# A change to a kernel

A Trainium2 kernel in raw Bass. Each change is traced through the code before it is run; then its result is given, and at the end why.

## The inputs

From the reference program:

~~~python
D_MODEL = 1024
BATCH = 1
SEQ = 512
DEPTH = 2
N_EVEN = (DEPTH + 1) // 2
N_ODD = DEPTH // 2
GDN_HEAD_DIM = 128
GDN_WIDTH = D_MODEL // 2
GDN_HEADS = GDN_WIDTH // GDN_HEAD_DIM
CONV_K = 4
CHUNK = 64
S5_WIDTH = D_MODEL - GDN_WIDTH
S5_GROUP = 16
S5_GROUPS = S5_WIDTH // S5_GROUP
S5_STATE = 64
SB_HEAD_DIM = 128
SB_HEADS = D_MODEL // SB_HEAD_DIM
QBLOCK = 128
FFN_HIDDEN = -(-8 * D_MODEL // (3 * 256)) * 256
EVEN_IN = 4 * GDN_WIDTH + 2 * GDN_HEADS + S5_WIDTH
NORM_EPS = 1e-6
kernel_name = "hybrid_gdn_s5_stickbreak_adaln"
~~~

The reference program's inputs, by name, type and shape:

~~~text
x: float32 [1, 512, 1024]
c: float32 [1, 1024]
ada_w: float32 [2, 1024, 6144]
ada_b: float32 [2, 6144]
norm_mix_w: float32 [2, 1024]
norm_ffn_w: float32 [2, 1024]
ffn_w_in: float32 [2, 1024, 5632]
ffn_w_out: float32 [2, 2816, 1024]
hy_w_in: float32 [1, 1024, 2568]
hy_conv_w: float32 [1, 4, 1536]
hy_a_log: float32 [1, 4]
hy_dt_bias: float32 [1, 4]
hy_head_norm_w: float32 [1, 128]
s5_lam_re: float32 [1, 32, 64]
s5_lam_im: float32 [1, 32, 64]
s5_log_dt: float32 [1, 32]
s5_b_re: float32 [1, 32, 64, 16]
s5_b_im: float32 [1, 32, 64, 16]
s5_c_re: float32 [1, 32, 16, 64]
s5_c_im: float32 [1, 32, 16, 64]
s5_d: float32 [1, 512]
s5_glu_w: float32 [1, 512, 512]
s5_glu_b: float32 [1, 512]
hy_w_out: float32 [1, 1024, 1024]
sb_w_in: float32 [1, 1024, 3072]
sb_w_out: float32 [1, 1024, 1024]
final_norm_w: float32 [1024]
~~~

## The kernel

This version passes the check below. Parts that the changes do not touch are left out, as marked.

~~~python
from contextlib import ExitStack
import numpy as np
import concourse.bass as bass
from concourse import mybir
F32 = mybir.dt.float32
F32R = mybir.dt.float32r
I32 = mybir.dt.int32
ALU = mybir.AluOpType
ACT = mybir.ActivationFunctionType
AX = mybir.AxisListType
P = 128
T = 512
D = 1024
KT = D // P
TT = T // P
F = 2816
# ... lines 17 to 20 left out
G, GH, GP = 32, 16, 64
PAIRS = G // 2
SC = 8
# ... lines 24 to 34 stand in the diff
              ("u", "w"), ("s0",), ("ws1",), ("s1",), ("ws2",), ("s2",), ("ws3",)]
GDN_AT = {}
for _stage in GDN_STAGES:
# ... lines 38 to 50 left out
def trunk(nc, x, c, ada_w, ada_b, norm_mix_w, norm_ffn_w, ffn_w_in, ffn_w_out, hy_w_in, hy_conv_w,
# ... lines 52 to 55 left out
    with ctx:
        base = -(-nc.sbuf_base // 64) * 64
        def at(name, offset, shape, dt=F32):
            return nc.alloc_sbuf_tensor_at(name, shape, dt, offset=base + round(offset * KB))
        h = at("h", 0, [P, KT, T])
        raw = [at(f"raw{s}", 16 + 8 * s, [P, 2048]) for s in range(2)]
        whi = [at(f"whi{s}", 32 + 8 * s, [P, 2048], F32R) for s in range(2)]
        wlo = [at(f"wlo{s}", 48 + 8 * s, [P, 2048], F32R) for s in range(2)]
        hn_hi = at("hn_hi", 64, [P, KT, T], F32R)
        hn_lo = at("hn_lo", 80, [P, KT, T], F32R)
# ... lines 66 to 71 stand in the diff
        norm_fold = at("norm_fold", 180.5, [P, KT + 1, 16])
        x_tok = at("x_tok", 64, [P, TT, D])
        x_sq = at("x_sq", 154, [P, TT, D])
        x_n = at("x_n", 120, [P, KT, T])
# ... lines 76 to 135 left out
        ones_r, tril_r = at("ones_r", 117, [P, P], F32R), at("tril_r", 117.5, [P, P], F32R)
        ident_r, below_r = at("ident_r", 118, [P, P], F32R), at("below_r", 118.5, [P, P], F32R)
        out_tok = at("out_tok", 64, [P, TT, D])
# ... lines 139 to 143 left out
        ident, ones, triu, tril, below = (small(n, [P, P])
                                          for n in ("ident", "ones", "triu", "tril", "below"))
        bd_lower = small("bd_lower", [P, P])
        level = [small(f"level{i}", [P, P]) for i in range(3)]
        tmp = [small(f"tmp{i}", [P, T]) for i in range(2)]
        S = at("S", 194.5, [P, NH, P])
        sq = small("sq", [P, T])
        skip = at("skip", 194.5, [GH, G, GH])
        sq_sum = small("sq_sum", [P, T])
# ... lines 153 to 155 left out
        vb = small("vb", [P, 93])
        ada_bias = small("ada_bias", [P, 96])
        mod = small("mod", [P, 96])
        c_col, c_act = small("c_col", [P, 8]), small("c_act", [P, 8])
        n_scale = small("n_scale", [P, KT])
        cst = small("cst", [P, 2])
        shift_bias = small("shift_bias", [P, 2])
# ... lines 163 to 184 left out
        root_row = diag[:, :, :].rearrange("p c i -> p (c i)")
# ... lines 186 to 191 left out
        CONV, NMIX, NFFN, NFIN, GLUB, HNW = 0, 48, 64, 80, 88, 92
        banks = ctx.enter_context(nc.psum_tensor("banks", [P, 8, T], F32))
        bank = [banks[:, i, :] for i in range(8)]
        flat = banks[:, :, :].rearrange("p b t -> p (b t)")
# ... lines 196 to 199 left out
        raw_in = [sem(f"raw{s}_loaded") for s in range(2)]
        hi_done, lo_done = sem("weights_hi_done"), sem("weights_lo_done")
        block_done, block_free = sem("block_done"), sem("block_free")
# ... lines 203 to 206 left out
        vec_t, vec_ready, c_ready = sem("vectors_turned"), sem("vectors_ready"), sem("c_ready_then_mod_folded")
        x_t, x_done = sem("x_turned"), sem("x_copied")
        xn_tok, xn_t, xn_done = sem("x_normed"), sem("x_normed_turned"), sem("x_normed_copied")
        ada0_ld = [sem(f"ada0_loaded{s}") for s in range(2)]
        first_ld = [sem(f"ada_first{g}_loaded") for g in range(8)]
        ba_rows, ba_copied = sem("ba_rows_summed"), sem("ba_rows_and_decay_rates")
        ada1_ld = [sem(f"ada1_loaded{s}") for s in range(2)]
        gate_ld = [sem(f"ada_gate{s}_loaded") for s in range(2)]
# ... lines 215 to 217 left out
        ada_used, mod_sum, mod_done = sem("ada_tiles_used"), sem("mod_summed"), sem("mod_ready")
# ... lines 219 to 222 left out
        pair_steps = sem("shift_products_and_first_pair")
        h_scaled, hi_norm, hn_done = sem("h_scaled"), sem("hn_hi_done"), sem("hn_done")
# ... lines 225 to 255 left out
        gate_act, up_mul, ff_hi_done = (sem(n) for n in (
            "gate_silu", "gate_times_up", "hidden_hi"))
# ... lines 258 to 262 left out
        sb_abs, cons_r = sem("sb_abs"), sem("rounded_constants")
# ... lines 264 to 266 left out
        fin_t, fin_copied, out_sem = sem("output_turned"), sem("output_copied"), sem("output_stored")
# ... lines 268 to 275 left out
        def pair_value(n, two):
            return 3 * n - 1 + two + n // 3
# ... lines 278 to 288 left out
        def carries():
            return tuple(q_pw[:, part, 0:7, :].rearrange("p s i -> p i s").unsqueeze(2)
                         .to_broadcast([P, PAIRS, 7, 7]) for part in range(2))
        def e_of(hd):
            return e_7 if hd == 7 else e_b
        def bc(ap, n):
# ... lines 295 to 300 stand in the diff
            def load_slot(n, s, views, first=False):
                if not first:
                    sp.wait_ge(lo_done, n - 1)
                for dst, src in views:
                    sp.dma_start(dst, src).then_inc(raw_in[s], 16)
            def cols(wt, col, k=KT, width=256):
                def views(s):
                    half = k // 2
                    dst = raw[s][:, 0:k * width].rearrange("p (k m) -> p k m", k=k)
                    src = wt[:, bass.ds(col, width)].rearrange("(k p) m -> p k m", p=P)
                    return [(dst[:, 0:half, :], src[:, 0:half, :]), (dst[:, half:k, :], src[:, half:k, :])]
                return views
# ... lines 313 to 426 left out
            with sp.Fori(0, 2) as i:
                for pair in range(2):
                    for kind in range(3):
                        s = (3 * pair + kind) % 2
                        load_slot(54 + 6 * i + 3 * pair + kind, s,
                                  cols(sb_w_in[0], kind * D + 256 * pair + 512 * i)(s))
            early, late = sb_w_out[0][0:6 * P, :], sb_w_out[0][6 * P:8 * P, :]
            with sp.Fori(0, 2) as i:
# ... lines 435 to 441 stand in the diff
                else:
                    sp.wait_ge(tok_act, 1)
                sp.dma_start(out[0].rearrange("(t p) d -> p t d", p=P)[:, t, :],
                             out_tok[:, t, :]).then_inc(out_sem, 16)
            sp.wait_ge(out_sem, 16 * TT)
        @block.tensor
        def _(pe):
            def pass3(o, lh, ll, rh, rl, first, last):
                pe.matmul(o, lh, rh, start=first, stop=False)
                pe.matmul(o, lh, rl, start=False, stop=False)
                return pe.matmul(o, ll, rh, start=False, stop=last)
            def gemm(b, s, j, rhs_hi, rhs_lo, k_tiles=KT, width=256, units=1, last_tile=None, between=None):
                mh = whi[s][:, 0:k_tiles * width].rearrange("p (k m) -> p k m", k=k_tiles)
                ml = wlo[s][:, 0:k_tiles * width].rearrange("p (k m) -> p k m", k=k_tiles)
# ... lines 456 to 464 left out
            def slot_ready(n):
                pe.wait_ge(lo_done, n + 1)
# ... lines 467 to 487 left out
            def halves(w_):
                return w_[:, :].rearrange("p (k two m) -> p k two m", k=KT, two=2)
# ... lines 490 to 879 left out
            def to_tokens(k):
                pe.wait_ge(h_scaled, 8 * 4 + k + 1)
                if k >= 2:
                    pe.wait_ge(fin_copied, k - 1)
                for t in range(TT):
                    last = pe.transpose(bank[4 + k % 2][:, t * P:(t + 1) * P],
                                        tmp[k % 2][:, t * P:(t + 1) * P], ident[:, :])
                last.then_inc(fin_t, 1)
# ... lines 888 to 890 left out
            def late_parts(b, half):
                def at_tile(k):
                    if k == 1:
                        folded_parts(b, 6 + 3 * half, 3, 3 + half)
                return at_tile
            def ffn(layer, slot, unit, n):
                for half, n_f in enumerate(HALVES):
                    def hidden_blocks(i, s, between=None, normed=0):
                        slot_ready(slot + 2 * i + s)
                        for two in range(2):
# ... lines 901 to 903 left out
                            else:
                                pe.wait_ge(block_free, unit + 4 * i + r - 3)
                            mh, ml = halves(whi[(slot + s) % 2]), halves(wlo[(slot + s) % 2])
                            for k in range(KT):
                                last = pass3(bank[r][:, :], mh[:, k, two, :], ml[:, k, two, :],
                                             hn_hi[:, k, :], hn_lo[:, k, :], k == 0, k == KT - 1)
                                if between is not None and two == 1 and k < KT - 1:
# ... lines 911 to 924 stand in the diff
                        with pe.Fori(0, n_f // 2) as i:
# ... lines 926 to 954 stand in the diff
                            gemm(s, (slot + s) % 2, 0, ff_hi, ff_lo, n_f, P, units=2,
                                 last_tile=unit if s == 0 else None)
                    slot, unit = slot + 8, unit + 16
            ffn(0, 16, B_FF0, 1)
            pe.wait_ge(cons_r, 1)
            def project(p_, m):
# ... lines 961 to 966 left out
                mh = whi[s][:, :].rearrange("p (k m) -> p k m", k=KT)
# ... lines 968 to 1089 left out
            values(7)
            first_heads(6)
            first_heads(7)
# ... lines 1093 to 1099 stand in the diff
        def _(act):
            count = [0]
            def step(ins):
                count[0] += 1
                ins.then_inc(act_step, 1)
                act.wait_ge(act_step, count[0])
# ... lines 1106 to 1109 left out
            def scaled(n, m):
                if m == 0:
                    act.wait_ge(factors, scale_value(n))
                act.activation(scaled_hi[n][:, m, :], h[:, m, :], ACT.Copy, scale=n_scale[:, m:m + 1])\
                   .then_inc(sc_hi_done, 1)
# ... lines 1115 to 1175 left out
            def hi(n, s, width=2048, first=False):
                act.wait_ge(raw_in[s], raw_value(n))
                if not first:
                    act.wait_ge(block_done, 2 * (n - 1))
                act.activation(whi[s][:, 0:width], raw[s][:, 0:width], ACT.Copy).then_inc(hi_done, 1)
            def hi_at(n0, i, per, s, width=2048):
                act.wait_ge(raw_in[s], 32 * (n0 // 2 + 1) + 16 * per * i)
                act.wait_ge(block_done, 2 * (n0 - 1) + 2 * per * i)
                act.activation(whi[s][:, 0:width], raw[s][:, 0:width], ACT.Copy).then_inc(hi_done, 1)
            def raw_value(n):
# ... lines 1186 to 1192 stand in the diff
                    norm_root(n)
                hi(slot + 1, (slot + 1) % 2)
                if n < 3:
# ... lines 1196 to 1206 left out
            def square(value, n, m, i=None):
                at_ = m if i is None else m + 4 * i
                act.wait_ge(block_free, value)
                act.wait_ge(sq_added, 8 * n + at_)
                act.activation(sq[:, :], h[:, at_, :], ACT.Square).then_inc(sq_done, 1)
# ... lines 1212 to 1379 left out
            def ffn(layer, slot, unit, n):
                act.preload_act_table(ACT.Silu)
                hidden = FT * layer
                for half, n_f in enumerate(HALVES):
                    def hidden_tiles(i, first=False):
                        for s in range(2):
# ... lines 1386 to 1396 left out
                            act.wait_ge(up_mul, m + 1)
                            act.activation(ff_hi[:, 2 * i + s, :], value[:, :], ACT.Copy)\
                               .then_inc(ff_hi_done, 1)
                    if half == 0:
                        hidden_tiles(0, True)
# ... lines 1402 to 1433 stand in the diff
            def projected(p_, m):
                kind, j, n = m // 2, m % 2, 2 * (p_ % 2)
                act.wait_ge(block_done, B_SB + 6 * p_ + m + 1)
# ... lines 1437 to 1521 left out
            for m in range(KT):
                if m < 4:
                    act.wait_ge(out_added, m + 1)
                else:
                    act.wait_ge(block_free, B_OUT1 + 6 + m - 3)
                act.wait_ge(sq_added, 8 * 3 + max(m - 1, 0) + 1)
                act.activation(sq_two[m % 2][:, :], h[:, m, :], ACT.Square).then_inc(sq_done, 1)
                if m > 1:
                    scaled(3, m - 2)
# ... lines 1531 to 1537 stand in the diff
        @block.vector
        def _(dve):
            count = [0]
            def step(ins):
                count[0] += 1
                ins.then_inc(dve_step, 1)
                dve.wait_ge(dve_step, count[0])
            TTO, TS, STT = dve.tensor_tensor, dve.tensor_scalar, dve.scalar_tensor_tensor
            MUL, ADD, SUB, MAX, MIN = ALU.mult, ALU.add, ALU.subtract, ALU.max, ALU.min
# ... lines 1547 to 1577 left out
            def fold(acc, part=0, parts=1):
                for n in range(parts):
                    last = dve.tensor_reduce(mod_fold[:, 32 * (part + n):32 * (part + n) + 32],
                                             acc[:, n * D:(n + 1) * D].rearrange("p (j a) -> p j a", a=32),
                                             AX.X, ADD, apply_transpose=True)
                return last
# ... lines 1584 to 1606 left out
            def mod_parts(n, part, parts=2):
                dve.wait_ge(mod_sum, n + 1)
                c_ = slice(8 * part, 8 * (part + parts))
                b = (0, 0, 7, 5, 4)[n]
                TTO(mod[:, c_], bank[b][:, c_], ada_bias[:, c_], ADD).then_inc(mod_done, 1)
# ... lines 1612 to 1619 left out
            def lo(n, s, width=2048):
                dve.wait_ge(hi_done, n + 1)
                TTO(wlo[s][:, 0:width], raw[s][:, 0:width], whi[s][:, 0:width].bitcast(F32), SUB)\
                    .then_inc(lo_done, 1)
            def norm_scale(n, scale_w, shift):
                dve.wait_ge(mod_done, (1, 2, 4, 5)[n])
                STT(n_scale[:, :], mod[:, shift + 8:shift + 16], 1.0, vb[:, scale_w:scale_w + 8],
                    ADD, MUL).then_inc(factors, 1)
            def scaled_lo_of(n, m):
                dve.wait_ge(sc_hi_done, 8 * (n - 1) + m + 1)
                STT(scaled_lo[n][:, m, :], h[:, m, :], n_scale[:, m:m + 1], scaled_hi[n][:, m, :].bitcast(F32),
                    MUL, SUB).then_inc(sc_done, 1)
# ... lines 1632 to 1645 left out
            def root_spread(n):
                dve.wait_ge(sd_done, root_value(n))
                step(dve.reciprocal(rstd[:, :], rstd[:, :]))
                for c_ in range(TT):
                    TS(diag[:, c_, :], ident[:, :], rstd[:, c_:c_ + 1], None, MUL).then_inc(factors, 1)
            def normed(n, k):
# ... lines 1652 to 1662 stand in the diff
            def late_norm(n, shift, slot, unit, banks_of, scale):
                root_spread(n)
                lo(slot + 1, (slot + 1) % 2)
# ... lines 1666 to 2010 left out
            def residual(value, b, gate, m, units=1):
                dve.wait_ge(block_done, value)
                STT(h[:, m, :], bank[b], mod[:, bass.ds(gate + m, 1)], h[:, m, :], MUL, ADD)\
                    .then_inc(block_free, units)
# ... lines 2015 to 2028 left out
            norm_scale(1, NFFN, 24)
            residual_blocks(B_OUT0, 12, 1, 16, (4, 5, 6, 7, 0, 1, 2, 3))
            late_norm(1, 24, 16, B_FF0, (0, 1), 1.0)
# ... lines 2032 to 2041 stand in the diff
                            value = tmp[1]
                            if first and s == 0:
                                value = sq_sum
                                dve.wait_ge(pair_steps, pair_value(n, 1))
                                dve.wait_ge(gate_act, m + 1)
# ... lines 2047 to 2059 left out
                            if with_gate:
                                for t in range(2 + 3 * s, 5 + 3 * s):
                                    ada0_tile(5, t)
                                if s == 1:
                                    dve.wait_ge(ada_used, 32)
                                    fold(gate_acc).then_inc(c_ready, 1)
                            if ada_i is not None:
                                dve.wait_ge(ada1_ld[s], 64 * half + 16 * ada_i)
                                dve.wait_ge(ada_used, 30 + 8 * half + s + 2 * ada_i)
                                STT(ada1_acc[:, :], ada1_in[s][:, :], c_act[:, bass.ds(ada_i * 2 + (s - 2), 1)],
# ... lines 2070 to 2126 stand in the diff
            late_norm(2, 48, 54, B_SB, PROJECT_BANKS, float(P) ** -0.5)
            dve.wait_ge(block_free, B_SB + 2)
            sums_cleared()
# ... lines 2130 to 2212 left out
            for m in range(KT):
# ... lines 2214 to 2222 left out
                if m == 0:
                    dve.wait_ge(pair_steps, RAW_71_READ)
                    lo(71, 1)
                if 4 <= m < 7:
                    scaled_lo_of(3, m - 4)
# ... lines 2228 to 2234 stand in the diff
            dve.wait_ge(fin_copied, KT)
            for t in range(3):
                TS(out_tok[:, t, :], out_tok[:, t, :], rstd[:, t:t + 1], None, MUL).then_inc(tok_dve, 1)
        @block.gpsimd
        def _(pool):
            count = [0]
            def step(ins):
                count[0] += 1
                ins.then_inc(pool_step, 1)
                pool.wait_ge(pool_step, count[0])
            MUL, ADD, SUB = ALU.mult, ALU.add, ALU.subtract
# ... lines 2246 to 2414 left out
~~~

## The check

Each version is built for the chip and then run in the instruction-level simulator with its race detector on. The run must end, and the outputs must be finite and agree with the reference within bounds. A version can fail by a data race, a semaphore race, a deadlock, NaN or inf, wrong values, a read of memory that it has not written, or a refusal by the build. The simulator fills memory that was never written with NaN and refuses most reads of bytes that still belong to an earlier tile. The race detector takes semaphore waits and drains, with what follows from them, as order. Queue order serves between TensorE's matmuls and transposes, except in the row-tile case below; on another engine it does not order a compute instruction's write after an earlier compute instruction's read, whatever the distance. It also counts as data races, when nothing orders them, two engines on one PSUM bank and 32-partition quadrant, reads included; two matmuls from different row tiles of one tiling mode into one bank and quadrant; and two Pool instructions in which different Q7 cores both read or both write the same 16 partitions, the cores being counted from each operand's start partition. A wait on an engine's compute instruction covers its earlier compute instructions. Most reads of SBUF or PSUM bytes last written under another tensor's name are refused, padding included.

## Change 1, to the kernel above

~~~diff
--- before.py
+++ after.py
@@ -24,11 +24,21 @@
 NC = T // SC
 HALVES = (12, 10)
 FT = sum(HALVES)
+PLAIN = 4
+T_AT = (0, 2, 1, 3)
+THIRDS = (8, 8, 6)
+IN_SLOT = (71, 87, 103)
+OUT_SLOT = tuple(a + b for a, b in zip(IN_SLOT, THIRDS))
+FIRST_Q = (0, 4, 12)
+LAST_Q = tuple(sum(THIRDS[:t + 1]) - PLAIN - 1 for t in range(3))
 B_U, B_QKV, B_Z, B_GLU, B_OUT0, B_FF0 = 0, 4, 16, 20, 24, 32
 FF_UNITS = 2 * (HALVES[0] + HALVES[1]) + 2 * 16
 B_SB = B_FF0 + FF_UNITS
 B_OUT1 = B_SB + 24
 B_FF1 = B_OUT1 + 10
+OUT_UNIT = tuple(B_FF1 + 2 * PLAIN + 16 * t for t in range(3))
+Q_SLOT = [IN_SLOT[t] + (PLAIN if t == 0 else 0) + q - FIRST_Q[t]
+          for t in range(3) for q in range(FIRST_Q[t], LAST_Q[t] + 1)]
 GDN_STAGES = [("gr",), ("kt", "vt"), ("lt",), ("at",), ("l",),
               ("d2", "d2t"), ("x1",), ("d4", "d4t"), ("x2",), ("d8t",), ("x3",), ("xt",),
               ("z0",), ("xc0",), ("xtc0",), ("z1",), ("xc1",), ("xtc1",), ("z2",), ("xtc2",),
@@ -66,6 +76,13 @@
         gs_hi, gs_lo = at("gs_hi", 116, [P, KT, T], F32R), at("gs_lo", 162, [P, KT, T], F32R)
         ff_hi = at("ff_hi", 96, [P, 12, T], F32R)
         ff_lo = at("ff_lo", 120, [P, 12, T], F32R)
+        ff1_hi, ff1_lo = at("ff1_hi", 96, [P, 8, T], F32R), at("ff1_lo", 112, [P, 8, T], F32R)
+        t_hi, t_lo = at("t_hi", 128, [P, 4, 4, 256], F32R), at("t_lo", 144, [P, 4, 4, 256], F32R)
+        t_full = at("t_full", 144, [P, 4, 4, 256])
+        sum_full = [at(f"sum_full{s}", o, [P, 3, 512]) for s, o in enumerate((166, 182))]
+        hn_full = at("hn_full", 160, [P, KT, T])
+        sum_hi = [at(f"sum_hi{s}", o, [P, 3, 512], F32R) for s, o in enumerate((160, 172))]
+        sum_lo = [at(f"sum_lo{s}", o, [P, 3, 512], F32R) for s, o in enumerate((166, 182))]
         ada1_in = [at(f"ada1_in{s}", 144 + 12 * s, [P, 3072]) for s in range(2)]
         ada1_acc = at("ada1_acc", 168, [P, 3072])
         qk_fold = at("qk_fold", 177.625, [P, 64])
@@ -295,6 +312,27 @@
             return ap.unsqueeze(2).to_broadcast([P, ap.shape[1], n])
         def perm(ap):
             return ap.rearrange("p (c j) -> p j c", j=SC)
+        gate_sum, hidden_new = first_ld[0], first_ld[1]
+        w_sums, sum_hi_done, sum_lo_done, seven, copied = first_ld[3:8]
+        t_shifted, t_summed, t_hi_done, t_done = gate_ld[0], gate_ld[1], ada0_ld[0], ada0_ld[1]
+        def after_first(n):
+            return 48 + n
+        def after_two(n):
+            return 16 + n
+        def after_ada(n):
+            return 144 + n
+        def quarters(w_):
+            return w_[:, :].rearrange("p (q k m) -> p q k m", q=4, k=4)
+        def slot_left(eng, n):
+            if n in Q_SLOT:
+                eng.wait_ge(seven, after_two(7 * Q_SLOT.index(n) + 7))
+            elif n < IN_SLOT[0] + PLAIN:
+                eng.wait_ge(block_done, B_FF1 + 2 * (n - IN_SLOT[0] + 1))
+            else:
+                t = max(t for t in range(3) if OUT_SLOT[t] <= n)
+                eng.wait_ge(block_done, OUT_UNIT[t] + 2 * (n - OUT_SLOT[t] + 1))
+        gate_bank, up_bank = (bank[4], bank[6]), (bank[5], bank[7])
+        first_terms, last_terms = sq, root_row
         block = ctx.enter_context(nc.Block())
         @block.sync
         def _(sp):
@@ -435,7 +473,26 @@
                 for s in range(2):
                     load_slot(66 + 2 * i + s, s, cols(early, 512 * i + 256 * s, k=6)(s))
             load_slot(70, 0, cols(late, 0, k=2, width=1024)(0))
-            ffn(1, 71)
+            def hidden_slot(n, tile):
+                b = n % 2
+                sp.wait_ge(lo_done, n - 1)
+                if n in Q_SLOT:
+                    dst = raw[b][:, :].rearrange("p (two k m) -> p k two m", k=KT, two=2)
+                else:
+                    dst = raw[b][:, :].rearrange("p (k two m) -> p k two m", k=KT, two=2)
+                for two in range(2):
+                    src = ffn_w_in[1][:, bass.ds(two * F + tile * P, P)]
+                    sp.dma_start(dst[:, :, two, :], src.rearrange("(k p) m -> p k m", p=P))\
+                      .then_inc(raw_in[b], 16)
+            tile = 0
+            for t, n_in in enumerate(THIRDS):
+                for j in range(n_in):
+                    hidden_slot(IN_SLOT[t] + j, tile + j)
+                rows = ffn_w_out[1][tile * P:(tile + n_in) * P, :]
+                for m in range(KT):
+                    n = OUT_SLOT[t] + m
+                    load_slot(n, n % 2, cols(rows, P * m, k=n_in, width=P)(n % 2))
+                tile += n_in
             for t in range(TT):
                 if t < 3:
                     sp.wait_ge(tok_dve, t + 1)
@@ -911,14 +968,13 @@
                                     between(k)
                             last.then_inc(block_done, 1)
                     if half == 0:
-                        first_pair(slot, unit, n, (0, 1), sums_at=2, rows_at=3 + layer)
+                        first_pair(slot, unit, n, (0, 1), sums_at=2, rows_at=3)
                         as_tiles_come(slot + 1, unit + 2, n, (2, 3), halves)
                         hidden_blocks(1, 0, normed=pair_value(n, 1))
                         hidden_blocks(1, 1)
-                        if layer == 0:
-                            hidden_blocks(2, 0)
-                            hidden_blocks(2, 1, gate_part)
-                        with pe.Fori(3 - layer, n_f // 2) as i:
+                        hidden_blocks(2, 0)
+                        hidden_blocks(2, 1, gate_part)
+                        with pe.Fori(3, n_f // 2) as i:
                             for s in range(2):
                                 hidden_blocks(i, s)
                     else:
@@ -926,29 +982,16 @@
                             for s in range(2):
                                 hidden_blocks(i, s)
                     slot, unit = slot + n_f, unit + 2 * n_f
-                    if layer == 1 and half == 1:
-                        for m in range(KT):
-                            s = m % 4
-                            slot_ready(slot + m)
-                            pe.wait_ge(block_free, unit + 2 * m - 3)
-                            gemm(s, (slot + m) % 2, 0, ff_hi, ff_lo, n_f, P, units=2,
-                                 last_tile=unit if m == 0 else None)
-                            if m > 0:
-                                to_tokens(m - 1)
-                        return
-                    first = 0
-                    if layer == 0:
-                        for m in range(3):
-                            slot_ready(slot + m)
-                            pe.wait_ge(block_free, unit + 2 * m - 3)
-                            gemm(m, (slot + m) % 2, 0, ff_hi, ff_lo, n_f, P, units=2,
-                                 last_tile=unit if m == 0 else None,
-                                 between=late_parts(5 - half, half) if m == 2 else None)
-                        slot_ready(slot + 3)
-                        pe.wait_ge(block_free, unit + 3)
-                        gemm(3, (slot + 3) % 2, 0, ff_hi, ff_lo, n_f, P, units=2)
-                        first = 1
-                    with pe.Fori(first, 2) as i:
+                    for m in range(3):
+                        slot_ready(slot + m)
+                        pe.wait_ge(block_free, unit + 2 * m - 3)
+                        gemm(m, (slot + m) % 2, 0, ff_hi, ff_lo, n_f, P, units=2,
+                             last_tile=unit if m == 0 else None,
+                             between=late_parts(5 - half, half) if m == 2 else None)
+                    slot_ready(slot + 3)
+                    pe.wait_ge(block_free, unit + 3)
+                    gemm(3, (slot + 3) % 2, 0, ff_hi, ff_lo, n_f, P, units=2)
+                    with pe.Fori(1, 2) as i:
                         for s in range(4):
                             slot_ready(slot + 4 * i + s)
                             pe.wait_ge(block_free, unit + 8 * i + 2 * s - 3)
@@ -1093,7 +1136,77 @@
             pe.wait_ge(sbo_done, 8)
             for m in range(KT):
                 last_heads(m)
-            ffn(1, 71, B_FF1, 3)
+            def plain_slot(j):
+                n, unit = IN_SLOT[0] + j, B_FF1 + 2 * j
+                slot_ready(n)
+                mh, ml = halves(whi[n % 2]), halves(wlo[n % 2])
+                for two in range(2):
+                    if j == 2:
+                        pe.wait_ge(pair_steps, pair_value(3, 1))
+                    else:
+                        pe.wait_ge(block_free, unit + two - 3)
+                    for k in range(KT):
+                        last = pass3(bank[2 * (j % 2) + two][:, :], mh[:, k, two, :], ml[:, k, two, :],
+                                     hn_hi[:, k, :], hn_lo[:, k, :], k == 0, k == KT - 1)
+                    last.then_inc(block_done, 1)
+            def half_product(o, wh, wl, rh, rl, first):
+                for k in range(4):
+                    pe.matmul(o, wh[:, k, :], rh[:, k, :], start=first and k == 0, stop=False, skip_group_check=True)
+                    pe.matmul(o, wh[:, k, :], rl[:, k, :], start=False, stop=False, skip_group_check=True)
+                    last = pe.matmul(o, wl[:, k, :], rh[:, k, :], start=False, stop=k == 3, skip_group_check=True)
+                last.then_inc(seven, 1)
+            def strassen_slot(n0, q0, i, j):
+                def t_ready(c_):
+                    if q0 == 0:
+                        pe.wait_ge(t_done, after_ada(T_AT.index(c_) + 1))
+                b, q = (n0 + j) % 2, i * 2 + (q0 + j)
+                corner = (up_bank[b][:, 0:256], gate_bank[b][:, 0:256], gate_bank[b][:, 256:512])
+                mh, ml = quarters(whi[b]), quarters(wlo[b])
+                sh, sl = (x_[:, :, :].rearrange("p c (k m) -> p c k m", k=4) for x_ in (sum_hi[b], sum_lo[b]))
+                early, late = slice(0, 256), slice(256, 512)
+                pe.wait_ge(lo_done, i * 2 + (n0 + j + 1))
+                pe.wait_ge(up_mul, q + (FT + PLAIN - 1))
+                half_product(corner[0], mh[:, 0], ml[:, 0], hn_hi[:, 0:4, early], hn_lo[:, 0:4, early], True)
+                t_ready(0)
+                half_product(corner[2], mh[:, 2], ml[:, 2], t_hi[:, 0], t_lo[:, 0], True)
+                pe.wait_ge(sum_lo_done, q + after_two(1))
+                pe.wait_ge(copied, q * 4 + after_two(1))
+                t_ready(1)
+                half_product(corner[0], sh[:, 1], sl[:, 1], t_hi[:, 1], t_lo[:, 1], False)
+                half_product(corner[1], mh[:, 1], ml[:, 1], hn_hi[:, 4:8, early], hn_lo[:, 4:8, early], False)
+                pe.wait_ge(copied, q * 4 + after_two(3))
+                t_ready(2)
+                half_product(corner[0], sh[:, 0], sl[:, 0], t_hi[:, 2], t_lo[:, 2], False)
+                half_product(corner[2], sh[:, 2], sl[:, 2], hn_hi[:, 4:8, late], hn_lo[:, 4:8, late], False)
+                pe.wait_ge(copied, q * 4 + after_two(4))
+                t_ready(3)
+                half_product(corner[0], mh[:, 3], ml[:, 3], t_hi[:, 3], t_lo[:, 3], False)
+            def out_block(t, m):
+                n, n_in = OUT_SLOT[t] + m, THIRDS[t]
+                mh, ml = (x_[n % 2][:, 0:n_in * P].rearrange("p (k m) -> p k m", k=n_in) for x_ in (whi, wlo))
+                slot_ready(n)
+                pe.wait_ge(block_free, max(B_FF1, OUT_UNIT[t] + 2 * m - 6))
+                if m == 0:
+                    pe.wait_ge(block_free, OUT_UNIT[t])
+                    pe.wait_ge(hidden_new, after_first(LAST_Q[t]))
+                for k in range(n_in):
+                    if m == 0 and k == n_in - 1:
+                        pe.wait_ge(hidden_new, after_first(LAST_Q[t] + 1))
+                    last = pass3(bank[m % 4][:, :], mh[:, k, :], ml[:, k, :], ff1_hi[:, k, :], ff1_lo[:, k, :],
+                                 k == 0, k == n_in - 1)
+                last.then_inc(block_done, 2)
+            first_pair(71, B_FF1, 3, (0, 1), sums_at=2, rows_at=4)
+            as_tiles_come(72, B_FF1 + 2, 3, (2, 3), halves)
+            plain_slot(2)
+            plain_slot(3)
+            for t in range(3):
+                with pe.Fori(0, (LAST_Q[t] + 1 - FIRST_Q[t]) // 2) as i:
+                    for j in range(2):
+                        strassen_slot(Q_SLOT[FIRST_Q[t]], FIRST_Q[t], i, j)
+                for m in range(KT):
+                    out_block(t, m)
+                    if t == 2 and m > 0:
+                        to_tokens(m - 1)
             to_tokens(KT - 1)
             mean_square(4)
         @block.scalar
@@ -1186,7 +1299,7 @@
                 return 32 * (n // 2 + 1)
             def norm_hi(n, shift, k):
                 act.wait_ge(h_scaled, 8 * n + k + 1)
-                act.activation(hn_hi[:, k, :], tmp[k % 2][:, :], ACT.Identity,
+                act.activation(hn_hi[:, k, :], hn_full[:, k, :] if n == 3 else tmp[k % 2][:, :], ACT.Identity,
                                bias=mod[:, shift + k:shift + k + 1]).then_inc(hi_norm, 1)
             def late_norm(n, shift, slot, unit):
                 if n == 3:
@@ -1402,32 +1515,24 @@
                     with act.Fori(1 - half, n_f // 2) as i:
                         hidden_tiles(i)
                     slot, unit, hidden = slot + n_f, unit + 2 * n_f, hidden + n_f
-                    final = layer == 1 and half == 1
                     if half == 0:
                         with act.Fori(0, 2) as i:
                             for s in range(4):
                                 hi_at(slot + 2 + s, i, 4, (slot + s) % 2, n_f * P if s < 2 else 2048)
                     else:
                         act.preload_act_table(ACT.Sqrt)
-                        if layer == 0:
-                            act.wait_ge(block_done, unit)
-                            act.activation(ones_r[:, :], ones[:, :], ACT.Copy)
-                            act.activation(ident_r[:, :], ident[:, :], ACT.Copy)
-                            act.activation(below_r[:, :], below[:, :], ACT.Copy)
-                            act.activation(tril_r[:, :], tril[:, :], ACT.Copy).then_inc(cons_r, 1)
+                        act.wait_ge(block_done, unit)
+                        act.activation(ones_r[:, :], ones[:, :], ACT.Copy)
+                        act.activation(ident_r[:, :], ident[:, :], ACT.Copy)
+                        act.activation(below_r[:, :], below[:, :], ACT.Copy)
+                        act.activation(tril_r[:, :], tril[:, :], ACT.Copy).then_inc(cons_r, 1)
                         for m in range(KT):
-                            if m == 6 and not final:
+                            if m == 6:
                                 hi(slot + 2 + m, (slot + m) % 2)
                             square(unit + 2 * m + 2, n + 1, m)
-                            if not final:
-                                scaled(n + 1, m)
+                            scaled(n + 1, m)
                             if m < 6:
                                 hi(slot + 2 + m, (slot + m) % 2, n_f * P)
-                            if final:
-                                act.wait_ge(fin_t, m + 1)
-                                act.activation(out_tok[:, :, m * P:(m + 1) * P],
-                                               bank[4 + m % 2].rearrange("p (t f) -> p t f", t=TT), ACT.Copy)\
-                                   .then_inc(fin_copied, 1)
                     slot, unit = slot + 8, unit + 16
             ffn(0, 16, B_FF0, 1)
             late_norm(2, 48, 54, B_SB)
@@ -1531,7 +1636,106 @@
             scaled(3, 6)
             scaled(3, 7)
             late_norm(3, 72, 71, B_FF1)
-            ffn(1, 71, B_FF1, 3)
+            def split(n, part):
+                b = n % 2
+                if part == 0:
+                    act.wait_ge(raw_in[b], raw_value(n))
+                    slot_left(act, n - 2)
+                    act.activation(whi[b][:, 0:1024], raw[b][:, 0:1024], ACT.Copy)
+                    return
+                act.wait_ge(w_sums, after_two(4 * Q_SLOT.index(n) + 2))
+                act.activation(whi[b][:, 1024:2048], raw[b][:, 1024:2048], ACT.Copy).then_inc(hi_done, 1)
+            def split_sums(q):
+                b = Q_SLOT[q] % 2
+                act.wait_ge(w_sums, after_two(4 * q + 4))
+                act.activation(sum_hi[b][:, :, :], sum_full[b][:, :, :], ACT.Copy).then_inc(sum_hi_done, 1)
+            def split_out(n, n_in):
+                act.wait_ge(raw_in[n % 2], raw_value(n))
+                slot_left(act, n - 2)
+                act.activation(whi[n % 2][:, 0:n_in * P], raw[n % 2][:, 0:n_in * P], ACT.Copy).then_inc(hi_done, 1)
+            def term(q, dst, src, after):
+                act.wait_ge(seven, after_two(7 * q + after))
+                act.activation(dst, src, ACT.Copy).then_inc(copied, 1)
+            def gate_of(q):
+                act.wait_ge(gate_sum, after_first(2 * q + 1))
+                act.activation(tmp[0][:, :], tmp[0][:, :], ACT.Silu).then_inc(gate_act, 1)
+            def hidden_hi(tile, at_, src):
+                act.wait_ge(up_mul, FT + tile + 1)
+                act.activation(ff1_hi[:, at_, :], src[:, :], ACT.Copy).then_inc(ff_hi_done, 1)
+            def shifted(k):
+                act.wait_ge(hn_done, 8 * 3 + k + 1)
+                act.activation(hn_full[:, k, :], hn_full[:, k, :], ACT.Identity, bias=mod[:, 72 + k:73 + k])\
+                   .then_inc(t_shifted, 1)
+            def plain_gate(j):
+                act.wait_ge(block_done, B_FF1 + 2 * j + 1)
+                act.activation(tmp[0][:, :], bank[2 * (j % 2)], ACT.Silu).then_inc(gate_act, 1)
+            def t_rounded(c_):
+                act.wait_ge(t_summed, after_two(c_ + 1))
+                act.activation(t_hi[:, T_AT[c_]], t_full[:, T_AT[c_]], ACT.Copy).then_inc(t_hi_done, 1)
+            act.preload_act_table(ACT.Silu)
+            act.wait_ge(pair_steps, pair_value(3, 0))
+            act.activation(sq[:, :], sq[:, :], ACT.Silu, bias=shift_bias[:, 0:1]).then_inc(gate_act, 1)
+            for k in range(3):
+                shifted(k)
+            hidden_hi(0, 0, sq_sum)
+            plain_gate(1)
+            hi(74, 0)
+            hidden_hi(1, 1, tmp[1])
+            for k in range(3, KT):
+                shifted(k)
+            plain_gate(2)
+            for c_ in range(4):
+                t_rounded(c_)
+            split(75, 0)
+            split(75, 1)
+            hidden_hi(2, 2, tmp[1])
+            split_sums(0)
+            plain_gate(3)
+            for t in range(3):
+                n_in = THIRDS[t]
+                for q in range(FIRST_Q[t], LAST_Q[t] + 1):
+                    n, b = Q_SLOT[q], Q_SLOT[q] % 2
+                    before, last = q > FIRST_Q[t], q == LAST_Q[t]
+                    x_, y_ = gate_bank[b], up_bank[b]
+                    if before:
+                        gate_of(q - 1)
+                    if last:
+                        split_out(n + 1, n_in)
+                    else:
+                        split(n + 1, 0)
+                    term(q, first_terms[:, 0:256], y_[:, 0:256], 1)
+                    if not last:
+                        split(n + 1, 1)
+                    if q > 0:
+                        act.wait_ge(gate_sum, after_first(2 * q))
+                    term(q, last_terms[:, 256:512], x_[:, 256:512], 2)
+                    if not last:
+                        split_sums(q + 1)
+                    term(q, first_terms[:, 256:512], y_[:, 0:256], 3)
+                    if before or t == 0:
+                        hidden_hi(q + PLAIN - 1, q - FIRST_Q[t] - 1 + (PLAIN if t == 0 else 0), tmp[1])
+                    term(q, last_terms[:, 0:256], y_[:, 0:256], 5)
+                q, n = LAST_Q[t], OUT_SLOT[t]
+                gate_of(q)
+                hidden_hi(q + PLAIN, n_in - 1, tmp[1])
+                split_out(n + 1, n_in)
+                if t == 2:
+                    act.preload_act_table(ACT.Sqrt)
+                for m in range(KT):
+                    if t == 2:
+                        square(OUT_UNIT[2] + 2 * m + 2, 4, m)
+                    if m < 6:
+                        split_out(n + 2 + m, n_in)
+                    if t < 2 and m == 5:
+                        split_sums(q + 1)
+                    if t < 2 and m == 6:
+                        split(n + KT, 0)
+                        split(n + KT, 1)
+                    if t == 2:
+                        act.wait_ge(fin_t, m + 1)
+                        act.activation(out_tok[:, :, m * P:(m + 1) * P],
+                                       bank[4 + m % 2].rearrange("p (t f) -> p t f", t=TT), ACT.Copy)\
+                           .then_inc(fin_copied, 1)
             norm_root(4)
             act.wait_ge(fin_rstd, 1)
             act.activation(out_tok[:, 3, :], out_tok[:, 3, :], ACT.Copy, scale=rstd[:, 3:4]).then_inc(tok_act, 1)
@@ -1652,11 +1856,12 @@
                 dve.wait_ge(factors, scale_value(n))
                 if k >= 2:
                     dve.wait_ge(hn_done, 8 * n + k - 1)
-                STT(tmp[k % 2][:, :], h[:, k, :], n_scale[:, k:k + 1], root_row, MUL, MUL)\
+                STT(hn_full[:, k, :] if n == 3 else tmp[k % 2][:, :], h[:, k, :], n_scale[:, k:k + 1], root_row,
+                    MUL, MUL)\
                     .then_inc(h_scaled, 1)
             def normed_lo(n, shift, k):
                 dve.wait_ge(hi_norm, 8 * n + k + 1)
-                STT(hn_lo[:, k, :], tmp[k % 2][:, :], mod[:, shift + k:shift + k + 1],
+                STT(hn_lo[:, k, :], hn_full[:, k, :] if n == 3 else tmp[k % 2][:, :], mod[:, shift + k:shift + k + 1],
                     hn_hi[:, k, :].bitcast(F32), ADD, SUB).then_inc(hn_done, 1)
             def sums_cleared():
                 dve.memset(sq_sum[:, :], 0.0).then_inc(sq_added, 1)
@@ -2032,10 +2237,9 @@
             def ffn(layer, slot, unit, n, gate):
                 hidden = FT * layer
                 for half, n_f in enumerate(HALVES):
-                    if layer == 0:
-                        if half == 1:
-                            mod_parts(3, 6, 3)
-                            step(dve.memset(ada1_acc[:, :], 0.0))
+                    if half == 1:
+                        mod_parts(3, 6, 3)
+                        step(dve.memset(ada1_acc[:, :], 0.0))
                     def hidden_tiles(i, ada_i=None, with_gate=False, first=False):
                         for s in range(2):
                             m = hidden + 2 * i + s
@@ -2070,57 +2274,44 @@
                                     ada1_acc[:, :], MUL, ADD).then_inc(ada_used, 1)
                     if half == 0:
                         hidden_tiles(0, first=True)
-                    if layer == 0 and half == 0:
+                    if half == 0:
                         step(dve.memset(ada1_acc[:, :], 0.0))
                         hidden_tiles(1, with_gate=True)
                         with dve.Fori(1, 5) as i:
                             hidden_tiles(i + 1, ada_i=i)
-                    elif layer == 0:
+                    else:
                         with dve.Fori(1, 5) as i:
                             hidden_tiles(i - 1, ada_i=i)
                         hidden_tiles(4)
-                    else:
-                        with dve.Fori(1 - half, n_f // 2) as i:
-                            hidden_tiles(i)
                     slot, unit, hidden = slot + n_f, unit + 2 * n_f, hidden + n_f
-                    if layer == 0 and half == 0:
+                    if half == 0:
                         mod_parts(2, 5, 1)
                         dve.wait_ge(mod_done, 3)
-                    final = layer == 1 and half == 1
                     if half == 0:
-                        if layer == 0:
-                            for s in range(4):
-                                residual(unit + 2 * s + 2, s, gate, s, units=2)
-                                lo(slot + 2 + s, (slot + s) % 2, n_f * P if s < 2 else 2048)
-                                if s == 0:
-                                    dve.wait_ge(ada_used, 40)
-                                    fold(ada1_acc, parts=3).then_inc(c_ready, 1)
-                        with dve.Fori(1 - layer, 2) as i:
+                        for s in range(4):
+                            residual(unit + 2 * s + 2, s, gate, s, units=2)
+                            lo(slot + 2 + s, (slot + s) % 2, n_f * P if s < 2 else 2048)
+                            if s == 0:
+                                dve.wait_ge(ada_used, 40)
+                                fold(ada1_acc, parts=3).then_inc(c_ready, 1)
+                        with dve.Fori(1, 2) as i:
                             for s in range(4):
                                 residual(unit + 8 * i + 2 * s + 2, s, gate, 4 * i + s, units=2)
                                 lo(slot + 2 + s + 4 * i, (slot + s) % 2, n_f * P if s < 2 else 2048)
                     else:
-                        if not final:
-                            norm_scale(n + 1, NMIX + 8, 48)
+                        norm_scale(n + 1, NMIX + 8, 48)
                         for m in range(KT):
                             residual(unit + 2 * m + 2, m % 4, gate, m, units=2)
-                            if final:
-                                if m >= 2:
-                                    dve.wait_ge(fin_t, m - 1)
-                                dve.wait_ge(block_free, unit + 2 * m + 2)
-                                TS(tmp[m % 2][:, :], h[:, m, :], vb[:, NFIN + m:NFIN + m + 1], None, MUL)\
-                                    .then_inc(h_scaled, 1)
-                            if m == 6 and not final:
+                            if m == 6:
                                 lo(slot + 2 + m, (slot + m) % 2)
                             fold_square(n + 1, m)
-                            if not final:
-                                scaled_lo_of(n + 1, m)
+                            scaled_lo_of(n + 1, m)
                             if m < 6:
                                 lo(slot + 2 + m, (slot + m) % 2, n_f * P)
-                            if m == 0 and not final:
+                            if m == 0:
                                 dve.wait_ge(ada_used, 48)
                                 fold(ada1_acc, parts=3).then_inc(c_ready, 1)
-                            if m == 5 and not final:
+                            if m == 5:
                                 shift_products(n + 1, 48, slot + 8)
                     slot, unit = slot + 8, unit + 16
             ffn(0, 16, B_FF0, 1, 40)
@@ -2228,7 +2419,138 @@
             for m in range(3, KT):
                 scaled_lo_of(3, m)
             late_norm(3, 72, 71, B_FF1, (0, 1), 1.0)
-            ffn(1, 71, B_FF1, 3, 88)
+            def plain_hidden(j):
+                dve.wait_ge(block_done, B_FF1 + 2 * j + 2)
+                dve.wait_ge(gate_act, FT + j + 1)
+                dve.wait_ge(block_free, B_FF1 + 2 * j)
+                TTO(tmp[1][:, :], tmp[0][:, :], bank[2 * (j % 2) + 1], MUL).then_inc(up_mul, 1)
+            def hidden_lo(tile, at_, src):
+                dve.wait_ge(ff_hi_done, FT + tile + 1)
+                last = TTO(ff1_lo[:, at_, :], src[:, :], ff1_hi[:, at_, :].bitcast(F32), SUB)
+                if tile < PLAIN:
+                    last.then_inc(block_free, 2)
+                else:
+                    last.then_inc(hidden_new, 1)
+            def t_low(n):
+                c_ = T_AT[n]
+                dve.wait_ge(t_hi_done, after_ada(n + 1))
+                dve.wait_ge(t_summed, after_two(4))
+                TTO(t_lo[:, c_], t_full[:, c_], t_hi[:, c_].bitcast(F32), SUB).then_inc(t_done, 1)
+            def sums_of(q):
+                b = Q_SLOT[q] % 2
+                a11, a12, a21, a22 = (raw[b][:, 512 * n:512 * n + 512] for n in range(4))
+                s3, s2, s4 = (sum_full[b][:, n, :] for n in range(3))
+                def first():
+                    dve.wait_ge(raw_in[b], 32 * (Q_SLOT[q] // 2 + 1))
+                    if q >= 2:
+                        dve.wait_ge(seven, after_two(7 * (q - 2) + 6))
+                    TTO(s3, a11, a21, ADD).then_inc(w_sums, 1)
+                def second():
+                    dve.wait_ge(w_sums, after_two(4 * q + 1))
+                    TTO(a21, a21, a22, ADD).then_inc(w_sums, 1)
+                    TTO(s2, s3, a22, ADD).then_inc(w_sums, 1)
+                def third():
+                    dve.wait_ge(w_sums, after_two(4 * q + 3))
+                    TTO(s4, s2, a12, ADD).then_inc(w_sums, 1)
+                return first, second, third
+            def low_sums(q):
+                b = Q_SLOT[q] % 2
+                dve.wait_ge(sum_hi_done, after_two(q + 1))
+                TTO(sum_lo[b][:, :, :], sum_full[b][:, :, :], sum_hi[b][:, :, :].bitcast(F32), SUB)\
+                    .then_inc(sum_lo_done, 1)
+            def gate_terms(q):
+                dve.wait_ge(seven, after_two(7 * q + 6))
+                dve.wait_ge(copied, after_two(4 * q + 3))
+                TTO(tmp[0][:, :], gate_bank[Q_SLOT[q] % 2], first_terms[:, :], ADD).then_inc(gate_sum, 1)
+            def up_terms(q):
+                dve.wait_ge(seven, after_two(7 * q + 7))
+                dve.wait_ge(copied, after_two(4 * q + 4))
+                TTO(up_bank[Q_SLOT[q] % 2][:, 256:512], last_terms[:, 0:256], last_terms[:, 256:512], ADD)\
+                    .then_inc(gate_sum, 1)
+            def gated(q):
+                dve.wait_ge(gate_act, FT + PLAIN + q + 1)
+                dve.wait_ge(gate_sum, after_first(2 * q + 2))
+                if q > 0:
+                    dve.wait_ge(hidden_new, after_first(q))
+                else:
+                    dve.wait_ge(block_free, OUT_UNIT[0])
+                STT(tmp[1][:, :], up_bank[Q_SLOT[q] % 2], -1.0, tmp[0][:, :], MUL, MUL).then_inc(up_mul, 1)
+            dve.wait_ge(pair_steps, pair_value(3, 1))
+            dve.wait_ge(gate_act, FT + 1)
+            STT(sq_sum[:, :], sq_sum[:, :], shift_bias[:, 1:2], sq[:, :], ADD, MUL).then_inc(up_mul, 1)
+            hidden_lo(0, 0, sq_sum)
+            plain_hidden(1)
+            lo(74, 0)
+            hidden_lo(1, 1, tmp[1])
+            dve.wait_ge(t_shifted, after_two(4))
+            TTO(t_full[:, 0], hn_full[:, 0:4, 0:256], hn_full[:, 0:4, 256:512], SUB).then_inc(t_summed, 1)
+            dve.wait_ge(t_shifted, after_two(KT))
+            TTO(t_full[:, 2], hn_full[:, 4:8, 256:512], hn_full[:, 0:4, 256:512], SUB).then_inc(t_summed, 1)
+            dve.wait_ge(t_summed, after_two(1))
+            STT(t_full[:, 1], t_full[:, 0], -1.0, hn_full[:, 4:8, 256:512], MUL, SUB).then_inc(t_summed, 1)
+            dve.wait_ge(t_summed, after_two(3))
+            STT(t_full[:, 3], t_full[:, 1], -1.0, hn_full[:, 4:8, 0:256], MUL, SUB).then_inc(t_summed, 1)
+            t_low(0)
+            t_low(1)
+            for part in sums_of(0):
+                part()
+            plain_hidden(2)
+            lo(75, 1)
+            low_sums(0)
+            t_low(2)
+            t_low(3)
+            hidden_lo(2, 2, tmp[1])
+            for t in range(3):
+                n_in = THIRDS[t]
+                for q in range(FIRST_Q[t], LAST_Q[t] + 1):
+                    n, before, last = Q_SLOT[q], q > FIRST_Q[t], q == LAST_Q[t]
+                    if not last:
+                        first, second, third = sums_of(q + 1)
+                        first()
+                    if before:
+                        gate_terms(q - 1)
+                    elif t > 0:
+                        residual(OUT_UNIT[t - 1] + 16, 3, 88, KT - 1, units=2)
+                    else:
+                        plain_hidden(3)
+                    if not last:
+                        second()
+                    if before:
+                        up_terms(q - 1)
+                    if not last:
+                        third()
+                    if before:
+                        gated(q - 1)
+                    lo(n + 1, (n + 1) % 2, n_in * P if last else 2048)
+                    if before:
+                        hidden_lo(q + PLAIN - 1, q - FIRST_Q[t] - 1 + (PLAIN if t == 0 else 0), tmp[1])
+                    elif t == 0:
+                        hidden_lo(3, 3, tmp[1])
+                    if not last:
+                        low_sums(q + 1)
+                q, n = LAST_Q[t], OUT_SLOT[t]
+                gate_terms(q)
+                up_terms(q)
+                gated(q)
+                hidden_lo(q + PLAIN, n_in - 1, tmp[1])
+                lo(n + 1, (n + 1) % 2, n_in * P)
+                for m in range(KT if t == 2 else KT - 1):
+                    residual(OUT_UNIT[t] + 2 * m + 2, m % 4, 88, m, units=2)
+                    if t == 2:
+                        if m >= 2:
+                            dve.wait_ge(fin_t, m - 1)
+                        dve.wait_ge(block_free, OUT_UNIT[2] + 2 * m + 2)
+                        TS(tmp[m % 2][:, :], h[:, m, :], vb[:, NFIN + m:NFIN + m + 1], None, MUL)\
+                            .then_inc(h_scaled, 1)
+                        fold_square(4, m)
+                    if m < 6:
+                        lo(n + 2 + m, (n + m) % 2, n_in * P)
+                    if t < 2 and m == 5:
+                        for part in sums_of(q + 1):
+                            part()
+                        low_sums(q + 1)
+                    if t < 2 and m == 6:
+                        lo(n + KT, n % 2)
             dve.wait_ge(sd_done, 8)
             dve.reciprocal(rstd[:, :], rstd[:, :]).then_inc(fin_rstd, 1)
             dve.wait_ge(fin_rstd, 1)
~~~

### Trace

1. The diff, in order.
   - Constants: PLAIN=4, THIRDS=(8,8,6), slot tables, OUT_UNIT, Q_SLOT.
   - New SBUF names: `ff1_*`, `t_*`, `t_full`, `sum_full/hi/lo`, `hn_full`.
   - Helpers: reused semaphores (`seven`, `copied`, `w_sums` and others), `quarters`, `slot_left`, `gate_bank`=(4,6), `up_bank`=(5,7), and `first_terms`/`last_terms` = `sq`/`root_row`.
   - SP: `hidden_slot`, with a quartered layout for Q slots.
   - PE: old `ffn` specialised to layer 0; new `plain_slot`, `strassen_slot`, `out_block`.
   - ACT: `norm_hi` takes `hn_full`; the old final branch is removed; `split`, `term`, `gate_of` and the schedule are new.
   - DVE: `normed` takes `hn_full`; sums, term additions, products and residuals are new.

2. Slot numbers. OUT_SLOT = (79, 95, 109) and LAST_Q = (3, 11, 17). Q_SLOT is 75..78, 87..94, 103..108, which makes 18 entries. The input thirds are 71..78, 87..94 and 103..108, each followed by eight output slots, the last being 116. `block_done` grows by 8 in the plain slots and 16 per output third, so OUT_UNIT = B_FF1 + 8 + 16t agrees.

3. Does the weight layout match `quarters`? SP views raw as `(two k m)`, so element offset is two*1024 + k*128. Quarter 0 is gate k 0..3 (a11), 1 is gate k 4..7 (a12), 2 is up k 0..3 (a21), 3 is up k 4..7 (a22). The DVE slices of 512 agree with this.

4. Is the algebra right? The sums are s3=a11+a21, a21'=a21+a22, s2=a11+a21+a22, s4=s2+a12. With the up rows negated these are Winograd's S3, -S1, -S2, S4. The activations are t0=B11-B12=-T1, t2=B22-B12=T3, t1=-t0-B22=-T2, t3=-t1-B21=T4. Products into `corner[0]` are P1, P6, P7 and -P4. `corner[2]` gets P5 and P3; `corner[1]` gets P2. The copies are P1, P5, P1+P6, P1+P6+P7. Gate early is P2+P1 and gate late is P5+P3+P1+P6. Negated up late is P1+P6+P7+P5, and `STT(..., -1.0, ...)` restores the sign. The values are right.

5. Accumulation bits. The first matmul of product 1 has start on the up bank. That of product 2 has start on the gate bank, clearing the whole bank's bits as the Trainium skill's PSUM page states. Product 4 has no start in columns 0:256 of that bank, finds clear bits and overwrites. Product 6 adds in columns 256:512, whose bits product 2 set. This holds.

6. SBUF overlaps. `sum_hi1` at 172..178 lies on `hn_full` at 160..176. `t_low` waits `t_summed` of after_two(4), so all `hn_full` reads are finished before `sums_of(0)` starts, and `split_sums(0)` waits for those sums. `sum_lo[b]` lies exactly on `sum_full[b]`, each element being read and replaced by one instruction; the next round rewrites `sum_full` after `seven` reaches 7(q-2)+6, past products 3, 5 and 6, the readers of the sums. No stale name is read.

7. Is `raw` changed under a reader? `TTO(a21, a21, a22, ADD)` waits for the first sum, and `split(n,1)` waits w_sums 4q+2 before copying the second half. `lo` follows `hi_done`, and the SP reload waits `lo_done` n-1. Ordered.

8. Does `gate_terms(q)` overwrite `tmp[0]` while `gated(q-1)` reads it? Between them stands `hidden_lo(q+PLAIN-1)`, which waits `ff_hi_done`; ACT posts that after up_mul ≥ FT+PLAIN+q, the increment of `gated(q-1)`. Covered.

9. Progress. PE for q waits up_mul q+25, the increment of `gated(q-2)`, issued on DVE in round q-1. It waits for `low_sums(q)`, also in round q-1. Sums for q+1 wait `seven` of 7(q-1)+6, already posted by PE's previous round. ACT's `gate_of(q-1)` needs `gate_terms(q-1)`, which needs only round q-1's copies. No cycle appears in the first, middle or last round.

10. PSUM banks inside one `strassen_slot`, product against copy. Take q=0: slot 75, b=1, gate bank 6, up bank 7, `seven` and `copied` counted above 16.
    - Product 1 writes bank 7, then seven=1. Copy 1 on ACT reads bank 7.
    - Product 2 writes bank 6, then seven=2. Copy 2, `term(q, last_terms[:, 256:512], x_[:, 256:512], 2)`, reads bank 6 and posts copied=2.
    - PE then executes `pe.wait_ge(copied, q * 4 + after_two(1))`, satisfied by copy 1 alone.
    - Product 3 writes bank 7, whose only outstanding reader was copy 1. Covered.
    - Product 4, `half_product(corner[1], mh[:, 1], ml[:, 1], ...)`, writes bank 6 columns 0:256. No wait stands between product 3 and product 4.
    - `pe.wait_ge(copied, q * 4 + after_two(3))` comes only after product 4.

11. Is copy 2 ordered before product 4 by another path? `sum_lo_done` q+1 follows `sum_hi_done` q+1 from `split_sums(q)`, which ACT issues before copy 1 of round q. `t_ready(1)` waits `t_done`, whose `t_hi_done` from ACT is earlier still. `up_mul` and `lo_done` at the slot's head are older. Copied=1 covers copy 1 and what precedes it on ACT, and copy 2 is later. Product 4 is also not ordered before copy 2, since copy 2 needs only seven=2. The two are unordered.

12. Middle round q=5: slot 88, b=0, banks 4 and 5. The wait is copied 16+21, which is again copy 1 of that round; copy 2 gives 38. Last round q=17: wait 16+69, copy 2 gives 86. The same gap stands in every one of the 18 rounds. On ACT the gap is widened, because copy 2 is held behind `split(n + 1, 1)` and, for q>0, `gate_sum` 2q.

13. Do disjoint columns excuse it? Product 4 writes columns 0:256 and copy 2 reads 256:512 of one bank, on all four quadrants. The Trainium skill's PSUM page says a TensorE write with a ScalarE read in one bank and quadrant collides even at disjoint columns, and the check counts it as a race.

14. The other pairs: product 5 on the up bank waits copied 3, product 6 on the gate bank then has copy 2 behind it, and product 7 waits copied 4. `gate_terms` waits seven 6, the last gate-bank product, and `up_terms` waits seven 7. Plain slots use banks 0..3 with `block_free` waits of B_FF1+3 and +4 for slot 3, both met by the pair posted after tile 1. These close. Whether the recycled load semaphores start at exactly 16, 48 and 144 depends on omitted lines.

15. Weighing: the arithmetic and progress hold on the printed lines. The unordered pair of product 4 and copy 2 on the gate bank is present on every schedule by semaphore order, first at q=0. The forecast is a data race by PSUM bank conflict.

Verdict before the run: it fails with a data race (chance of passing: 5 in 100).

### Result

The version failed with a data race.

~~~text
PsumBankConflict: PSUM bank conflict (core 0): Activation READ(banks) and the earlier PE WRITE(banks) both use PSUM bank 6, partitions 0-31, and nothing orders them: the earlier instruction is PE instruction #4838 and engine Activation is only synchronized with PE instructions through #4814.
Prior Instruction I-5844 :  PE Matmult out=[dt.float32@banks_set+3072:[[4096, 128], [1, 256]]] in=[dt.float32r@hn_hi_56_set+3584:[[4096, 128], [1, 256]], dt.float32r@wlo1_55_set+896:[[2048, 128], [1, 128]]] start_tensor_calc=False stop_tensor_calc=True tile_size=(128, 128) tile_position=(0, 0)  update:S[ada_first6_loaded]++1
Current Instruction I-8173 : ACT Activation wait:S[ada_first6_loaded]>=18 out=[dt.float32@diag_187_set+256:[[512, 128], [1, 256]]] in=[dt.float32@banks_set+3328:[[4096, 128], [1, 256]], 0, 1, 0] func=ActivationFunctionType.Copy  update:S[ada_first7_loaded]++1
~~~

## Trying a fix

Steps 10 to 12 found this fault. PE #4838 is product 4's last matmul at q=0, `wlo1` offset 896, bank 6; the Activation reading `banks` +3328 is copy 2, released by `ada_first6_loaded` (`seven`) at 18. Product 4 lacks a wait for `copied` at `q * 4 + after_two(2)`.

~~~diff
--- before.py
+++ after.py
@@ -1174,4 +1174,5 @@
                 t_ready(1)
                 half_product(corner[0], sh[:, 1], sl[:, 1], t_hi[:, 1], t_lo[:, 1], False)
+                pe.wait_ge(copied, q * 4 + after_two(2))
                 half_product(corner[1], mh[:, 1], ml[:, 1], hn_hi[:, 4:8, early], hn_lo[:, 4:8, early], False)
                 pe.wait_ge(copied, q * 4 + after_two(3))
~~~

Product 4 now starts only after copy 2 has left the gate bank, in all 18 rounds. Copy 2 needs product 2, the weight sums of q+1 and `gate_sum` 2q; those need only PE's previous round and, in a third's first round, the plain or output slots before it, so the new wait adds no cycle. The remaining products already wait for their copies. The risk is a second fault behind this one, in bank use or in the starting counts of the recycled semaphores, which rest on omitted lines. Chance of passing: 85 in 100.

The patched version passed the check.

The pass confirms that the wait for `copied` at `q * 4 + after_two(2)` cures the race; the patched version was not run on a chip. It gives up product 4's overlap with copy 2; product 3 still may overlap it. Moving product 4 below the existing `after_two(3)` wait would also order them. The forecast's "those need only PE's previous round" is false of product 2, which is earlier in the same round.

## Why change 1 failed

The rule, from the check and the message, is that two engines on one bank and quadrant need order even at disjoint columns. Before the change each printed feed-forward group owned a whole bank, guarded by `block_done` and `block_free`, or by `pair_steps` where the first pair's banks are used again. The PSUM page says the same of silicon, so a chip can be harmed too where the accesses overlap in time: a collision error and mostly wrong read data. This version on a chip is not run.

The trace in hindsight. Steps 10 and 11 decided it, with 13 giving the rule; they name exactly the reported pair.

Step 9 is false in "needs only round q-1's copies": `gate_terms(q-1)` also waits `seven` at 16 + 7(q-1)+6. Its "also in round q-1" fails at q=0, where `low_sums(0)` comes before every round, and at q=4 and 12, where `low_sums` is issued among the previous third's residuals. Its "the increment of `gated(q-2)`, issued on DVE in round q-1" fails at q=0 and 1, where `plain_hidden(2)` and `plain_hidden(3)` post the count, and at q=5 and 13, where `gated(3)` and `gated(11)` stand in the tail after the previous third's last round. No cycle follows, and the patched version ran to the end.

Step 12 overreaches in "copy 2 is held behind `split(n + 1, 1)`": under `if not last` that call is absent at q=3, 11 and 17, though the race remains there. The forecast's "the weight sums of q+1" has the same exception.

Step 14 left the recycled semaphores' starting values to omitted lines. The patched version keeps the code's offsets and passes, which supports them in the simulator.

To carry over. When several partial products share a PSUM bank and another engine copies one half out midway, check for each later matmul into that bank, in either half, that it is ordered against that very copy. A wait that counts the copy, or a later compute instruction of the copying engine, gives that order; a wait that counts only an earlier copy does not.
